# A change to a kernel

A Trainium2 kernel in Tile for eight cores. Each change is traced through the code before it is run; then its result is given, and at the end why.

## The inputs

From the reference program:

~~~python
D_MODEL = 1024
BATCH = 1
SEQ = 256
DEPTH = 2
DEC_BATCH = 1
DEC_SEQ = 1024
PAST_LEN = 256
GRID_W = 64
D_HYENA = 256
D_SCONV = 256
N_HEADS = 8
QK_NOPE = 64
QK_ROPE = 32
QK_DIM = QK_NOPE + QK_ROPE
V_DIM = 64
D_MLA = N_HEADS * V_DIM
D_MIX = D_HYENA + D_SCONV + D_MLA
Q_LORA = 256
KV_LORA = 128
ROPE_THETA = 10000.0
HY_EMB = 33
HY_BANDS = (HY_EMB - 1) // 2
HY_FF = 64
HY_FAST_DECAY = 0.3
HY_SLOW_DECAY = 1.5
HY_TARGET = 1e-2
HY_SHIFT = 0.05
D_FF = ((8 * D_MODEL) // 3 + 255) // 256 * 256
N_IN = 3 * D_HYENA + 3 * D_SCONV + Q_LORA + KV_LORA + QK_ROPE
EPS = 1e-6
Q_BLOCK = 128
kernel_name = 'hybrid_hyena_sconv_mla_diffusion_step'
~~~

The reference program's inputs, by name, type and shape, before any split over the cores:

~~~text
x_prompt: bfloat16 [1, 256, 1024]
x_sample: bfloat16 [1, 1024, 1024]
cache_ckv: bfloat16 [1, 2, 256, 128]
cache_kpe: bfloat16 [1, 2, 256, 32]
c: bfloat16 [1, 1024]
c_ctx: bfloat16 [1024]
w_mod: bfloat16 [2, 1024, 6144]
b_mod: bfloat16 [2, 6144]
g_norm1: bfloat16 [2, 1024]
w_in: bfloat16 [2, 1024, 1952]
hy_conv: bfloat16 [2, 3, 768]
hy_w1: bfloat16 [2, 33, 64]
hy_b1: bfloat16 [2, 64]
hy_freq: bfloat16 [2, 64]
hy_w2: bfloat16 [2, 64, 64]
hy_b2: bfloat16 [2, 64]
hy_w3: bfloat16 [2, 64, 512]
hy_bias: bfloat16 [2, 256]
sc_conv: bfloat16 [2, 3, 256]
g_q: bfloat16 [2, 256]
w_uq: bfloat16 [2, 256, 768]
g_kv: bfloat16 [2, 128]
w_ukv: bfloat16 [2, 128, 1024]
g_qh: bfloat16 [2, 96]
g_kh: bfloat16 [2, 96]
g_grp: bfloat16 [2, 1024]
w_out: bfloat16 [2, 1024, 1024]
g_norm2: bfloat16 [2, 1024]
w_ff_gate: bfloat16 [2, 1024, 2816]
w_ff_up: bfloat16 [2, 1024, 2816]
w_ff_down: bfloat16 [2, 2816, 1024]
~~~

## The kernel

This version passes the check below. Parts that the changes do not touch are left out, as marked.

~~~python
import math
import numpy as np
import ml_dtypes
import concourse.bass as bass
from concourse import mybir
F32 = mybir.dt.float32
BF = mybir.dt.bfloat16
HF = mybir.dt.float16
AF = mybir.ActivationFunctionType
ALU = mybir.AluOpType
AX = mybir.AxisListType
RG = [list(range(8))]
EPS = 1e-6
T = 160
# ... lines 15 to 63 left out
def kernel(tc, ins, outs):
    nc = tc.nc
    V, S, G, PE, SY = nc.vector, nc.scalar, nc.gpsimd, nc.tensor, nc.sync
# ... lines 67 to 83 left out
    wn0, wp0 = wn.copy(), wp.copy()
# ... lines 85 to 94 left out
    with ExitStack() as es:
# ... lines 96 to 109 left out
        def bc(ap, shape):
            return ap.broadcast_to(shape)
# ... lines 112 to 117 left out
        def bulk(out, in_, depth=3, gate=None):
# ... lines 119 to 123 left out
            CHAIN.append(i)
# ... lines 125 to 129 left out
        G.dma_start(out=ident[:], in_=d_id[:, :])
# ... lines 131 to 134 left out
        def load_wm(l):
            ws = []
            for hh in range(2):
                w = fp.tile([128, 8, 384], BF, tag="wmod", name="wmod", bufs=2)
                bulk(w[:], ins["w_mod"][l][:, hh * 384:(hh + 1) * 384].rearrange("(k p) n -> p k n", p=128))
                ws.append(w)
# ... lines 141 to 179 left out
        sgn = cp.tile([128, 1], F32, name="sgn")
        def load_win(l):
            wl = wi.tile([128, 8, 416], BF, tag="winl", name="winl", bufs=1)
            w = wi.tile([128, 8, 1536], BF, tag="win", name="win", bufs=1)
            src = ins["w_in"][l].rearrange("(k p) n -> p k n", p=128)
            def D(o, i):
                SY.dma_start(out=o, in_=i)
            D(wl[:], src[:, :, 1536:1952])
            for a in range(0, 1536, 384):
                D(w[:, :, a:a + 384], src[:, :, a:a + 384])
# ... lines 190 to 193 left out
        G.dma_start(out=vrow[32:44, :], in_=rows(ins["b_mod"][:, :]))
        G.dma_start(out=vrow[0:16, :], in_=rows(ins["g_norm1"][:, :]))
        G.dma_start(out=vrow[16:32, :], in_=rows(ins["g_norm2"][:, :]))
        G.dma_start(out=vrow[44:48, :], in_=rows(ins["g_q"][:, :]))
        G.dma_start(out=vrow[48:50, :], in_=ins["g_kv"][:, :])
        WM0 = load_wm(0)
        SY.dma_start(out=xin[:], in_=ins["x_sample"][0])
        SY.dma_start(out=xinp[:], in_=ins["x_prompt"][0])
        SY.dma_start(out=sgn[:], in_=d_sgn[:, :])
# ... lines 203 to 208 left out
        for l in range(2):
            uq = cp.tile([128, 2, 96], BF, name=f"uq{l}")
            SY.dma_start(out=uq[:], in_=ins["w_uq"][l].rearrange("(k p) n -> p k n", p=128))
            uqs.append(uq)
            w = cp.tile([128, 128], BF, name=f"ukv{l}")
            SY.dma_start(out=w[:], in_=ins["w_ukv"][l])
            wukv.append(w)
# ... lines 216 to 222 left out
        ET = mybir.EngineType
        hand0 = tc.manual_schedule(engines={ET.PE, ET.DVE, ET.Activation})
# ... lines 225 to 230 left out
        ors = cp.tile([128, 2], F32, name="ors")
        G.memset(ors[:], 1.0)
        orr = cp.tile([128, 2], F32, name="orr")
        ones = {}
        for n in (1024, 512, 256, 128):
            ones[n] = cp.tile([128, 128], BF, name=f"ones{n}")
            G.memset(ones[n][:], 1.0 / n)
        epst = {}
        for n in (1, 96, 128, 512):
            epst[n] = cp.tile([128, 1], F32, name=f"eps{n}")
            G.memset(epst[n][:], EPS * n)
        def table_log_exp():
            tc.keep_in_program_order(S.preload_act_table_set("natural_log_exp_and_others"))
        def rstd_of(out, in_, n=1):
            S.activation(out, in_, AF.Ln, bias=epst[n][0:out.shape[0], :])
            S.activation(out, out, AF.Exp, scale=-0.5)
        lat = pp.tile([128, LAT], HF, name="lat")
        G.memset(lat[:, 480:640], 0.0)
        gath = pp.tile([128, 10, LAT], HF, name="gath")
        G.memset(gath[:, 0, 672:704], 0.0)
        G.memset(gath[:, 9, 672:704], 0.0)
        zsend = pp.tile([128, 8, 64], HF, name="zsend")
        zrecv = pp.tile([128, 8, 64], HF, name="zrecv")
# ... lines 254 to 256 left out
        orecv = pp.tile([128, 8, 128], HF, name="orecv")
        KT = pp.tile([97, 1536], HF, name="KT")
        QT = pp.tile([97, 1280], HF, name="QT")
        VA = pp.tile([128, 12, 65], HF, name="VA")
        cT = cp.tile([128, 8, 2], HF, name="cT")
        vec = cp.tile([128, 114], F32, name="vec")
        def cond_rows():
# ... lines 264 to 274 stand in the diff
        mods, Ab = [None, None], [None, None]
        MODP = {}
        def mod_own(l, wm):
            pm = ACC()
            for m in range(6):
                for k in range(8):
                    PE.matmul(pm[:, 2 * m:2 * m + 2], wm[m // 3][:, k, (m % 3) * 128:(m % 3 + 1) * 128], cT[:, k, :], start=(k == 0), stop=(k == 7))
                yield
            MODP[l] = V.tensor_tensor(out=modp[:, l, :].rearrange("p (m g) -> p m g", g=2), in0=pm[:, 0:12].rearrange("p (m g) -> p m g", g=2),
                            in1=bc(vec[:, 102 + 6 * l:108 + 6 * l].unsqueeze(2), [128, 6, 2]), op=ALU.add)
        def mod_gather(l):
            with tc.collective(replica_groups=RG, shared_outs=[modg[:, l]], sems=1) as cc:
                (rv,) = cc.sems
                inc = cc.remote_dma_broadcast_einops(modg[:, l], modp[:, l], remote_sem=rv, repeat="R p f -> S p R f")
                cc.wait_inc(rv, inc, acquire=[modg[:, l]])
            def put():
                mod_put(l)
            return put
        def mod_put(l):
# ... lines 294 to 296 left out
            for i, (si, gi) in enumerate(((1, 0), (4, 16))):
                V.scalar_tensor_tensor(out=ab[:, i], in0=md[:, si], scalar=1.0,
                                       in1=bc(vec[:, gi + 8 * l:gi + 8 * l + 8].unsqueeze(2), [128, 8, 2]), op0=ALU.add, op1=ALU.mult)
# ... lines 300 to 304 left out
        def norm_ms(sq):
# ... lines 306 to 309 left out
            rstd_of(rstd[:], ms[:, 0:T])
            return rstd
        def warm(n):
            p = P()
            for _ in range(n):
                PE.matmul(p[:, 0:128], ones[1024][:], ones[1024][:], start=True, stop=True)
        kfs = []
        def filt_mlp():
            w2f = fp.tile([128, 128], BF, name="w2f")
            prf = fp.tile([128, 3], F32, name="prf")
            G.memset(w2f[:], 0.0)
# ... lines 321 to 325 left out
        def filt_stage(st):
# ... lines 327 to 334 left out
            for a, b in ch:
                p = P()
                PE.matmul(p[:, 0:b - a], lw[:], cur[:, a:b], start=True, stop=True)
                V.tensor_scalar(u[:, a:b], p[:, 0:b - a], prf[:, st:st + 1], prf[:, 2:3], ALU.add, ALU.mult)
            yield
            for a, b in ch:
                V.tensor_scalar(n1[:, a:b], u[:, a:b], MAGIC, -MAGIC, ALU.add, ALU.add)
            for a, b in ch:
                V.tensor_tensor(out=u[:, a:b], in0=u[:, a:b], in1=n1[:, a:b], op=ALU.subtract)
            yield
            for a, b in ch:
                S.activation(hn[:, a:b], u[:, a:b], AF.Sin, scale=2 * math.pi * (1.0 - 1e-6))
        def filt_taps(l):
            hw = fp.tile([128, 10, 2, 32], F32, tag="hw", name="hw")
            q = slice(64 * l, 64 * l + 64)
            for a, n in ((0, 8), (8, 2)):
                p = P()
                for k in range(n):
                    PE.matmul(p[:, k * 64:(k + 1) * 64], FL["h"][q, (a + k) * 128:(a + k + 1) * 128], FL["w3b"][q].rearrange("k h c -> k (h c)"), start=True, stop=True)
                V.tensor_tensor(out=hw[:, a:a + n], in0=p[:, 0:n * 64].rearrange("p (k h c) -> p k h c", k=n, h=2), in1=FL["win"][:, a:a + n], op=ALU.mult)
            pm2 = fp.tile([128, 10, 2, 64], HF, tag="pm2", name="pm2", bufs=2)
            V.tensor_tensor(out=pm2[:, :, 0, 0:32], in0=hw[:, :, 0], in1=hw[:, :, 1], op=ALU.add)
            V.tensor_tensor(out=pm2[:, :, 0, 32:64], in0=hw[:, :, 0], in1=hw[:, :, 1], op=ALU.subtract)
            V.tensor_scalar(pm2[:, :, 1], pm2[:, :, 0], sgn[:], None, ALU.mult)
            return pm2
        def filt_dft(l, pm2):
            kr = cp.tile([128, 5, 2, 32], HF, name=f"kr{l}")
            ki = cp.tile([128, 5, 2, 2, 32], HF, name=f"ki{l}")
            for a, nj, f0, nf, mat in ((0, 8, 0, 4, cs), (8, 2, 4, 1, csp)):
                tmps = []
                for i in range(2):
                    p = P()
                    for f in range(nf):
                        for k in range(nj):
                            PE.matmul(p[:, f * 128:(f + 1) * 128], mat[:, i, k, f * 128:(f + 1) * 128], pm2[:, a + k].rearrange("p b c -> p (b c)"), start=(k == 0), stop=(k == nj - 1))
                        yield
                    t_ = fp.tile([128, 512], F32, tag="kt", name="kt", bufs=2)[:].rearrange("p (f c) -> p f c", f=4)
                    V.tensor_tensor(out=t_[:, 0:nf], in0=p[:, 0:nf * 128].rearrange("p (f c) -> p f c", c=128), in1=FL["rot"][:, f0:f0 + nf, i], op=ALU.mult)
                    tmps.append(t_)
                kk = fp.tile([128, 4, 2, 2, 32], F32, tag="kk", name="kk")
                V.tensor_tensor(out=kk[:, 0:nf].rearrange("p f b h c -> p f (b h c)"), in0=tmps[0][:, 0:nf], in1=tmps[1][:, 0:nf], op=ALU.add)
                for b in range(2):
                    V.scalar_tensor_tensor(out=kr[:, f0:f0 + nf, b], in0=bc(FL["bia"][:, l].unsqueeze(1), [128, nf, 32]), scalar=1.0 / (nf * 256), in1=kk[:, 0:nf, b, 0], op0=ALU.mult, op1=ALU.add)
# ... lines 378 to 403 stand in the diff
        SY.dma_start(out=vrow2[16:52, :], in_=ins["hy_conv"][:, :, :].rearrange("l t (a b) -> (l t a) b", b=128))
        SY.dma_start(out=vrow2[52:64, :], in_=ins["sc_conv"][:, :, :].rearrange("l t (a b) -> (l t a) b", b=128))
        for a in range(0, 1536, 384):
            after(SY.dma_start(out=w0[:, :, a:a + 384], in_=win_src0[:, :, a:a + 384]), tiny)
        ckp = cp.tile([128, 4, 32], BF, name="ckp")
        SY.dma_start(out=ckp[:], in_=ins["cache_kpe"][0].rearrange("l (t p) c -> p (l t) c", p=128))
        ck = fp.tile([128, 4, 128], BF, name="ck")
# ... lines 411 to 415 left out
        warm(40)
        def norm_h(rstd, a, b, early=None):
            h = wk.tile([128, 8, T], HF, tag="h", name="h", bufs=1)
            xn = wk.tile([128, 8, T], HF, tag="xn", name="xn", bufs=1)
            def xmul(q):
                k2 = slice(2 * q, 2 * q + 2)
                V.tensor_tensor(out=xn[:, k2, 0:128], in0=x[:, k2, 0:128], in1=bc(rstd[:, 0:128].unsqueeze(1), [128, 2, 128]), op=ALU.mult)
            V.tensor_tensor(out=xn[:, :, 128:160], in0=x[:, :, 128:160], in1=bc(rstd[:, 128:160].unsqueeze(1), [128, 8, 32]), op=ALU.mult)
# ... lines 424 to 428 left out
            V.tensor_tensor(out=xn[:, :, 128:160], in0=xn[:, :, 128:160], in1=bc(a[:, :, 1:2], [128, 8, 32]), op=ALU.mult)
            V.tensor_tensor(out=h[:, :, 128:160], in0=xn[:, :, 128:160], in1=bc(b[:, :, 1:2], [128, 8, 32]), op=ALU.add)
            for q in range(4):
# ... lines 432 to 434 left out
                V.tensor_scalar(h[:, k, 0:128], xn[:, k, 0:128], a[:, k, 0:1], b[:, k, 0:1], ALU.mult, ALU.add)
                k = 2 * q + 1
                S.activation(h[:, k, 0:128], xn[:, k, 0:128], AF.Identity, scale=a[:, k, 0:1], bias=b[:, k, 0:1])
            return h
        def front_mm(l):
# ... lines 440 to 452 left out
            qv = [p[:, 0:384].rearrange("p (t c) -> p t c", t=4) for p in qb]
            AK = wk.tile([128, 768], F32, tag="mix", name="AK")[:].rearrange("p (t c) -> p t c", t=8)
            jk = wk.tile([128, 3, T], BF, tag="sql", name="jk")[:].rearrange("p a b -> p (a b)")[:, 0:384].rearrange("p (t c) -> p t c", t=4)
            rk = wk.tile([128, 8], F32, tag="qr1", name="rk")
            rq = wk.tile([128, 8], F32, tag="qr0", name="rq")
            for b in range(2):
                S.activation(AK[:, 4 * b:4 * b + 4], kv[b], AF.Square)
                V.tensor_reduce(rk[:, 4 * b:4 * b + 4], AK[:, 4 * b:4 * b + 4], AX.X, ALU.add)
            rstd_of(rk[:], rk[:], 96)
            return kv, qv, vb, AK, jk, rk, rq
        def project_in(l, rstd, WIN):
            wl, W = WIN
            if l == 0:
                h = norm_h(rstd, None, None, early=mod_put0)
            else:
                h = norm_h(rstd, Ab[l][:, 0], mods[l][:, 0])
            hbv = lat[:, 672:704].rearrange("p (k c) -> p k c", c=4)
            V.tensor_copy(hbv[:, :, 0:2], h[:, :, 0:128:127])
            V.tensor_copy(hbv[:, :, 2:4], h[:, :, 128:160:31])
            pl = P()
            pk = P()
            for i in range(3):
                for k in range(8):
# ... lines 476 to 483 stand in the diff
            for i in range(2):
                PE.matmul(msl[:, 0:T], ones[256][:], sql[:, i], start=(i == 0), stop=(i == 1))
            PE.matmul(msl[:, T:2 * T], ones[128][:], sql[:, 2], start=True, stop=True)
            S.copy(lat[0:32, 480:640], pk[0:32, 0:T])
# ... lines 488 to 497 stand in the diff
                                       in1=rl[:, 0 if i < 2 else 1], op0=ALU.mult, op1=ALU.mult)
            with tc.collective(replica_groups=RG, shared_outs=[gath[:]], sems=1) as cc:
                (rv,) = cc.sems
                inc = cc.remote_dma_broadcast_einops(gath[:, 1:9, :], lat[:], remote_sem=rv, repeat="R p f -> S p R f")
                cc.wait_inc(rv, inc, acquire=[gath[:]])
            ub = wk.tile([128, 12, 164], HF, tag="ub", name="ub")
            for g3 in range(4):
                if l == 0 and g3 == 1:
                    gains()
                    cl = context_latents()
                    next(cl)
                    pm2s.append(filt_taps(0))
                if l == 0 and g3 == 2:
                    next(cl)
# ... lines 512 to 531 left out
                def evac(g3=g3, pvw=pvw):
                    S.copy(ub[:, 3 * g3:3 * g3 + 3, 1:129], pvw[:, :, 0:128])
# ... lines 534 to 548 left out
        G.memset(zsend[:], 0.0)
        G.memset(ysend[:], 0.0)
        G.memset(osend[:], 0.0)
        G.memset(KT[96:97, :], 1.0)
        G.memset(VA[:, :, 64:65], 1.0)
        gqk, M1, M2 = [], [], []
        def gains():
            for l in range(2):
                gf = cp.tile([128, 2, 96], F32, name=f"gqk{l}")
# ... lines 558 to 561 left out
                gqk.append(gf)
            V.tensor_scalar(gkv[:], vec[:, 100:102], 128 ** 0.5, None, ALU.mult)
        def rope_tables():
            for l in range(2):
                gf = gqk[l]
                m1 = cp.tile([128, 2, 8, 32], F32, name=f"m1_{l}")
                m2 = cp.tile([128, 2, 8, 32], F32, name=f"m2_{l}")
                for j in (1, 0):
                    G.tensor_tensor(out=m1[:, j], in0=rope[:, :, 0], in1=bc(gf[:, j, 64:96].unsqueeze(1), [128, 8, 32]), op=ALU.mult)
                    for h in range(2):
                        for a in range(2):
                            o = a * 16 + h * 8
                            oo = a * 16 + (1 - h) * 8
                            G.tensor_tensor(out=m2[:, j, :, o:o + 8], in0=rope[:, :, 1, o:o + 8],
                                            in1=bc(gf[:, j, 64 + oo:72 + oo].unsqueeze(1), [128, 8, 8]), op=ALU.mult)
                M1.append(m1)
                M2.append(m2)
        gkv = cp.tile([128, 2], F32, name="gkv")
        cxT = cp.tile([128, 4, 128], HF, name="cxT")
        def context_latents():
            sqc = fp.tile([128, 1280], F32, tag="fu", name="sqc")[:, 0:512].rearrange("p (t c) -> p t c", t=4)
            S.activation(sqc, ck[:], AF.Square)
            rsc = fp.tile([128, 4], F32, name="rsc")
            V.tensor_reduce(rsc[:], sqc, AX.X, ALU.add)
            rstd_of(rsc[:], rsc[:], 128)
            cn = fp.tile([128, 4, 128], HF, name="cn")
            V.tensor_tensor(out=cn[:], in0=ck[:], in1=bc(rsc[:].unsqueeze(2), [128, 4, 128]), op=ALU.mult)
            yield
# ... lines 590 to 592 left out
            for l in range(2):
                S.activation(cxT[:, 2 * l:2 * l + 2], ptc[:, l * 256:(l + 1) * 256].rearrange("p (t c) -> p t c", t=2), AF.Copy, scale=gkv[:, l:l + 1])
            yield
        def plain_norm(src, n, l, js, name):
# ... lines 597 to 599 left out
            S.activation(a[:, 0:n], src, AF.Square)
            V.tensor_reduce(r[:, 0:n], a[:, 0:n], AX.X, ALU.add)
            rstd_of(r[:, 0:n], r[:, 0:n], 96)
            V.tensor_tensor(out=a[:, 0:n], in0=src, in1=bc(r[:, 0:n].unsqueeze(2), [128, n, 96]), op=ALU.mult)
            for i, j in enumerate(js):
                V.tensor_tensor(out=o[:, 2 * i:2 * i + 2], in0=a[:, 2 * i:2 * i + 2], in1=bc(gqk[l][:, j].unsqueeze(1), [128, 2, 96]), op=ALU.mult)
            return o
        def context_keys(l):
# ... lines 608 to 613 left out
            S.copy(VA[:, 10:12, 0:64], pm[:, 192:320].rearrange("p (t c) -> p t c", t=2))
            def put():
                pt = PH()
                for i in range(2):
                    PE.transpose(pt[0:96, i * 128:(i + 1) * 128], o[:, i, :], ident16[:])
                S.copy(KT[0:96, 1280:1536], pt[0:96, 0:256])
# ... lines 620 to 625 left out
        def conv(dst, src, base, tile_i, stride, E=None):
# ... lines 627 to 630 left out
            E.tensor_scalar(dst, src[:, 0:162], wv(0), None, ALU.mult)
            E.scalar_tensor_tensor(out=dst, in0=src[:, 1:163], scalar=wv(1), in1=dst, op0=ALU.mult, op1=ALU.add)
            E.scalar_tensor_tensor(out=dst, in0=src[:, 2:164], scalar=wv(2), in1=dst, op0=ALU.mult, op1=ALU.add)
        def front(l, open_wa, banks, ub, edges):
            puts = [edges(0)]
            kv, qv, vb, AK, jk, rk, rq, evac = banks
            AQ = wk.tile([128, 2, T], F32, tag="rl", name="AQ")[:].rearrange("p a b -> p (a b)")[:, 0:256].rearrange("p (t c) -> p t c", t=8)
            OK = wk.tile([128, 8, T], HF, tag="ymix", name="OK")[:].rearrange("p a b -> p (a b)")[:, 0:768].rearrange("p (t c) -> p t c", t=8)
            OQ = wk.tile([128, 8, T], HF, tag="xn", name="OQ", bufs=1)[:].rearrange("p a b -> p (a b)")[:, 0:768].rearrange("p (t c) -> p t c", t=8)
            cv = wk.tile([128, 6, 162], HF, tag="cv", name="cv")
            gt = wk.tile([128, 2, 162], HF, tag="scv", name="gt")
            zz = wk.tile([128, 2, 162], HF, tag="zz", name="zz")
            for t_ in range(4):
                S.activation(jk[:, t_ % 4], qv[t_ // 4][:, t_ % 4], AF.Square, accum_out=rq[:, t_:t_ + 1])
            for b in range(2):
                V.tensor_tensor(out=AK[:, 4 * b:4 * b + 4], in0=kv[b], in1=bc(rk[:, 4 * b:4 * b + 4].unsqueeze(2), [128, 4, 96]), op=ALU.mult)
# ... lines 647 to 654 stand in the diff
                else:
                    tt = wk.tile([128, 8, T], HF, tag="h", name="qt", bufs=1)[:].rearrange("p a b -> p (a b)").bitcast(F32)
                t1, t2 = (tt[:, 256 * i:256 * i + 256].rearrange("p (t c) -> p t c", t=8) for i in range(2))
                G.tensor_tensor(out=t1, in0=a, in1=M1[l][:, j], op=ALU.mult)
                xs_ = a.rearrange("p t (a h i) -> p t a h i", a=2, h=2)
                ts_ = t2.rearrange("p t (a h i) -> p t a h i", a=2, h=2)
                ms_ = M2[l][:, j].rearrange("p t (a h i) -> p t a h i", a=2, h=2)
                for h in range(2):
                    V.tensor_tensor(out=ts_[:, :, :, h], in0=xs_[:, :, :, 1 - h], in1=ms_[:, :, :, h], op=ALU.mult)
                if j:
                    V.tensor_tensor(out=o[:, :, 0:64], in0=AK[:, :, 0:64], in1=bc(gqk[l][:, 1, 0:64].unsqueeze(1), [128, 8, 64]), op=ALU.mult)
                V.tensor_tensor(out=o[:, :, 64:96], in0=t1, in1=t2, op=ALU.add)
            def qk_put(src, dst):
                for t0 in (0, 4):
                    pt = PH()
                    for i in range(4):
                        PE.transpose(pt[0:96, i * 128:(i + 1) * 128], src[:, t0 + i, :], ident16[:])
                    (V.tensor_copy if t0 == 4 else S.copy)(dst[0:96, t0 * 128:(t0 + 4) * 128], pt[0:96, 0:512])
            def pool_tap(tap):
                c = 48 + 18 * l + tap * 6 + 4
                wv2 = bc(vec[:, c:c + 2].unsqueeze(2), [128, 2, 162])
                dst = cv[:, 4:6] if tap == 0 else gt[:]
                G.tensor_tensor(out=dst, in0=ub[:, 4:6, tap:tap + 162], in1=wv2, op=ALU.mult)
                if tap:
                    G.tensor_tensor(out=cv[:, 4:6], in0=cv[:, 4:6], in1=gt[:], op=ALU.add)
# ... lines 680 to 685 stand in the diff
            puts[0]()
            evac()
            pool_tap(0)
            pool_tap(1)
            pool_tap(2)
            conv(cv[:, 2], ub[:, 2], 48 + 18 * l, 2, 6)
            conv(cv[:, 3], ub[:, 3], 48 + 18 * l, 3, 6)
            edges(1)()
            S.copy(VA[:, 0:8, 0:64], vb[:, 0:512].rearrange("p (t c) -> p t c", t=8))
            wa = open_wa()
            zp4 = wa.tile([128, 2, 128], HF, tag="zp4", name="zp4")
            glp = wa.tile([128, 5, 256], HF, tag="glp", name="glp")
            for b_ in (2, 3, 0, 1):
                G.tensor_copy(glp[:, b_].rearrange("p (r t) -> p r t", r=8), gath[:, 1:9, b_ * T + 128:b_ * T + 160])
            G.tensor_copy(glp[:, 4].rearrange("p (r t) -> p r t", r=8), gath[:, 1:9, 640:672])
            def hyena_in():
                V.tensor_tensor(out=zz[:], in0=cv[:, 2:4], in1=cv[:, 4:6], op=ALU.mult)
                for j in range(2):
                    V.tensor_copy(zp4[:, j].rearrange("p (r t) -> p r t", r=4), bc(zz[:, j, 130:162].unsqueeze(1), [128, 4, 32]))
                yield
# ... lines 706 to 709 left out
                S.copy(zsend[:, :, 0:32], pz[:, 0:256].rearrange("p (s c) -> p s c", s=8))
                S.activation(zsend[:, :, 32:64], pzp[:, 0:256].rearrange("p (s c) -> p s c", s=8), AF.Copy, scale=mskt[:])
                with tc.collective(replica_groups=RG, shared_outs=[zrecv[:]], sems=1) as cc:
                    (rv,) = cc.sems
                    inc = cc.remote_dma_broadcast_einops(zrecv[:], zsend[:], remote_sem=rv, rearrange="R p S f -> S p R f")
                    cc.wait_inc(rv, inc, acquire=[zrecv[:]])
                yield
            return wa, cv, hyena_in, glp
        def prompt_qkv(l, wa, glp):
            pm = P()
            for i in range(2):
                c = slice(i * 128, (i + 1) * 128)
                PE.matmul(pm[:, i * 96:i * 96 + 64], glp[:, 2, c], wukv[l][:, 0:64], start=True, stop=True)
                PE.matmul(pm[:, i * 96 + 64:i * 96 + 96], glp[0:32, 3, c], ident[0:32, 0:32], start=True, stop=True)
                for k in range(2):
                    PE.matmul(pm[:, 192 + i * 96:288 + i * 96], glp[:, k, c], uqs[l][:, k, :], start=(k == 0), stop=(k == 1))
                PE.matmul(pm[:, 384 + i * 64:448 + i * 64], glp[:, 2, c], wukv[l][:, 64:128], start=True, stop=True)
            o = wk.tile([128, 8, T], HF, tag="ymix", name="pno")[:].rearrange("p a b -> p (a b)")[:, 0:384].rearrange("p (t c) -> p t c", t=4)
# ... lines 728 to 748 stand in the diff
            mx = wa.tile([128, 4, 3], F32, tag="mx", name="mx", bufs=3)
            nm = wa.tile([128, 4], HF, tag="nm", name="nm", bufs=3)
            spans = [(0, 512), (512, 1024), (1280, 1536)] if half < 2 else [(1024, 1280)]
            n = 0
            for i, qt in enumerate(qts):
                for j, (a, b) in enumerate(spans):
                    p = P()
                    PE.matmul(p[:, 0:b - a], QT[0:96, qt * 128:(qt + 1) * 128], KT[0:96, a:b], start=True, stop=True)
                    V.tensor_reduce(mx[:, i, j:j + 1], p[:, 0:b - a], AX.X, ALU.max)
                    for g in fill.get(n, ()):
                        next(g, None)
                    n += 1
            V.tensor_reduce(nm[:, 0:nq], mx[:, 0:nq, 0:len(spans)], AX.X, ALU.max, negate=True)
            def put():
                pr_ = P()
                for i in range(nq):
                    PE.matmul(pr_[96:97, i * 128:(i + 1) * 128], nm[:, i:i + 1], ident[:], start=True, stop=True)
                q0 = qts[0] * 128
                S.copy(QT[96:97, q0:q0 + nq * 128], pr_[96:97, 0:nq * 128])
                yield
            return put()
        def attend(half, wa):
            q0 = 512 * half
            if half < 2:
# ... lines 773 to 779 left out
                for ki, t_ in enumerate(ks):
                    p = P()
                    PE.matmul(p[:, 0:512], KT[0:97, t_ * 128:(t_ + 1) * 128], QT[0:97, q0:q0 + 512], start=True, stop=True)
                    pt_ = wa.tile([128, 512], HF, tag="pt", name="pt", bufs=4)
                    S.activation(pt_[:], p[:, 0:512], AF.Exp)
                    pend.append((ki, t_, pt_))
                    if len(pend) > 3:
                        pv()
                    yield
                while pend:
                    pv()
                yield
                ov = o[:, 0:260].rearrange("p (s c) -> p s c", s=4)
                rec = wa.tile([128, 4, 1], F32, tag="rec", name="rec", bufs=2)
                V.reciprocal(rec[:], ov[:, :, 64:65])
                V.tensor_tensor(out=osend[:, 4 * half:4 * half + 4, 0:64], in0=ov[:, :, 0:64], in1=bc(rec[:], [128, 4, 64]), op=ALU.mult)
                return
            pts = []
            for t_ in (8, 9):
                p = P()
                PE.matmul(p[:, 0:256], KT[0:97, t_ * 128:(t_ + 1) * 128], QT[0:97, q0:q0 + 256], start=True, stop=True)
                pt_ = wa.tile([128, 256], HF, tag="pt2", name="pt2", bufs=2)
                S.activation(pt_[:, 0:256], p[:, 0:256], AF.Exp)
                pts.append((pt_, t_))
                yield
            for hh in range(2):
                o = ACC()
                for i in range(4):
                    s_ = 4 * hh + i
                    for ki, (pt_, t_) in enumerate(pts):
                        PE.matmul(o[0:32, i * 65:(i + 1) * 65], pt_[:, s_ * 32:(s_ + 1) * 32], VA[:, t_, :], start=(ki == 0), stop=(ki == 1))
                ov = o[0:32, 0:260].rearrange("p (s c) -> p s c", s=4)
                rec = wa.tile([128, 4, 1], F32, tag="rec", name="rec", bufs=2)
                V.reciprocal(rec[0:32], ov[:, :, 64:65])
# ... lines 814 to 821 stand in the diff
                for f in range(n):
                    for i in range(2):
                        for k in range(8):
                            lt = mat[:, i, k if n == 4 else k // 4, f * 128:(f + 1) * 128]
                            PE.matmul(p[:, (2 * f + i) * 64:(2 * f + i + 1) * 64], lt, zx[:, k, pr_i], start=(k == 0), stop=(k == 7))
                    yield
        def long_conv_mul(l, wa, banks, Ys):
            kr, ki = kfs[l]
            for pr_i, (f0, n) in enumerate(((0, 4), (4, 1))):
                zv = banks[pr_i][:, 0:n * 128].rearrange("p (f i c) -> p f i c", f=n, i=2)
                A_ = wa.tile([128, 512], F32, tag="hyA", name="hyA", bufs=1)[:, 0:512].rearrange("p (f i c) -> p f i c", f=4, i=2)
                B_ = wa.tile([128, 512], F32, tag="hyB", name="hyB", bufs=1)[:, 0:512].rearrange("p (f i c) -> p f i c", f=4, i=2)
# ... lines 834 to 836 left out
                Y = wa.tile([128, 4, 2, 64], HF, tag="hyY", name="hyY", bufs=2)
                for i in range(2):
                    V.tensor_tensor(out=Y[:, 0:n, i], in0=A_[:, 0:n, i], in1=B_[:, 0:n, 1 - i], op=ALU.add)
                Ys.append(Y)
                yield
        def long_conv_out(l, wa, Ys):
            for pr_i, (n, mat) in enumerate(((4, cs), (1, csp))):
# ... lines 844 to 846 left out
                for t_ in range(8):
                    idx = 0
                    for f in range(n):
                        for i in range(2):
                            if t_ == 4 and f == 0 and i == 0:
                                yield
# ... lines 853 to 860 left out
                yb = wa.tile([128, 8, 32], F32, tag="yb", name="yb")
                S.activation(yb[0:m], pvw[:, :, 1], AF.Copy, scale=sgn[0:m, :])
                V.tensor_tensor(out=ysend[0:m, :, oc:oc + 32], in0=pvw[:, :, 0], in1=yb[0:m], op=ALU.add)
                yield
        def pool_conv(dst, src, base, stride, tmp):
            for tap in range(3):
                c = base + tap * stride
                w = bc(vec[:, c:c + 2].unsqueeze(2), [128, 2, 162])
                G.tensor_tensor(out=tmp if tap else dst, in0=src[:, :, tap:tap + 162], in1=w, op=ALU.mult)
                if tap:
                    G.tensor_tensor(out=dst, in0=dst, in1=tmp, op=ALU.add)
        def short_conv(l, ub, cv, res):
# ... lines 873 to 875 left out
            G.tensor_tensor(out=pc_[:], in0=ub[:, 8:10], in1=ub[:, 10:12], op=ALU.mult)
            sc = wk.tile([128, 2, 162], HF, tag="scv", name="scv")
            pool_conv(sc[:], pc_[:], 84 + 6 * l, 2, tmp)
            yield
            mix = wk.tile([128, 768], F32, tag="mix", name="mix")[:, 0:4 * T].rearrange("p (a t) -> p a t", a=4)
            for c0, c1, uo in ((0, 128, 0), (128, 160, 130)):
                G.tensor_tensor(out=mix[:, 2:4, c0:c1], in0=sc[:, :, uo:uo + c1 - c0], in1=ub[:, 6:8, uo + 1:uo + 1 + c1 - c0], op=ALU.mult)
# ... lines 883 to 885 left out
            def grp_norm_a(j):
                V.tensor_tensor(out=sqm[:, 2 * j:2 * j + 2], in0=mix[:, 2 * j:2 * j + 2], in1=mix[:, 2 * j:2 * j + 2], op=ALU.mult)
                msg = P()
                for i in range(2):
                    PE.matmul(msg[:, 0:T], ones[256][:], sqm[:, 2 * j + i], start=(i == 0), stop=(i == 1))
                rg = rgs[j] = wk.tile([128, T], F32, tag="rstd", name="rg", bufs=2)
                rstd_of(rg[:], msg[:, 0:T])
            def grp_norm_b(j):
                rg = rgs[j]
                for i in range(2):
                    c = 32 + 8 * l + 2 * j + i
                    V.scalar_tensor_tensor(out=ymix[:, 2 * j + i], in0=mix[:, 2 * j + i], scalar=vec[:, c:c + 1], in1=rg[:], op0=ALU.mult, op1=ALU.mult)
            res.extend([ymix, mix, grp_norm_a, grp_norm_b])
            yield
        def final_quarter(q):
# ... lines 901 to 903 left out
            S.copy(fs[:, q], pf[:, 0:256])
# ... lines 905 to 909 left out
        for l in range(2):
# ... lines 911 to 913 left out
            else:
# ... lines 915 to 917 left out
                with tc.manual_schedule(engines={ET.PE, ET.DVE, ET.Activation}):
                    ub, edges, banks = project_in(1, norm_ms(sq), WIN)
            if l == 0:
                later_loads()
                WM1 = load_wm(1)
            hand = tc.manual_schedule(engines={ET.PE, ET.DVE, ET.Activation, ET.Pool})
            hand.__enter__()
            wa_es = ExitStack()
            def open_wa():
                wi_es.close()
# ... lines 928 to 968 stand in the diff
                (rv,) = cc.sems
# ... lines 970 to 985 stand in the diff
            yc = wa.tile([128, 2, 256], HF, tag="yc", name="yc")
            V.tensor_copy(yc[:, 0].rearrange("p (r c) -> p r c", r=8), yrecv[:, :, 0:32])
            V.tensor_copy(yc[0:32, 1].rearrange("p (r c) -> p r c", r=8), yrecv[0:32, :, 32:64])
            for j in range(2):
                PE.transpose(py[:, j * T:j * T + 128], yc[:, 0, j * 128:(j + 1) * 128], ident16[:])
                PE.transpose(py[:, j * T + 128:(j + 1) * T], yc[0:32, 1, j * 128:(j + 1) * 128], ident16[0:32, 0:32])
# ... lines 992 to 999 stand in the diff
                pass
            with tc.collective(replica_groups=RG, shared_outs=[orecv[:]], sems=1) as cc:
# ... lines 1002 to 1009 stand in the diff
                fes.close()
                wf = es.enter_context(tc.sbuf_pool(name="ffw", bufs=1, reuse_waits="tile"))
            wo = wf.tile([128, 8, 1024], BF, tag="wo", name="wo", bufs=1)
            for i in range(2):
                bulk(wo[:, 4 * i:4 * i + 4], ins["w_out"][l][512 * i:512 * i + 512].rearrange("(k p) n -> p k n", p=128), gate=GATE[l])
            GU, WD = [], []
            for g in range(11):
# ... lines 1017 to 1020 left out
                D(w[:, :, 1], ins["w_ff_up"][l][:, c].rearrange("(k p) n -> p k n", p=128))
                GU.append(w)
                w = wf.tile([128, 2, 1024], BF, tag="wd", name="wd", bufs=4)
                D(w[:], ins["w_ff_down"][l][c, :].rearrange("(k p) n -> p k n", p=128))
                WD.append(w)
            accs = [ACC(), ACC(), ACC()]
            def acc_of(m):
                return accs[m % 3][:, (m // 3) * T:(m // 3 + 1) * T]
# ... lines 1029 to 1042 stand in the diff
                PE.transpose(po[:, j * T + 128:(j + 1) * T], on[0:32, 1, j * 128:(j + 1) * 128], ident16[0:32, 0:32])
            for j in range(4):
                c = 8 * l + 4 + j
                if j % 2:
                    V.tensor_scalar(ymix[:, 4 + j], po[:, j * T:(j + 1) * T], gat[:, c:c + 1], None, ALU.mult)
                else:
                    S.activation(ymix[:, 4 + j], po[:, j * T:(j + 1) * T], AF.Copy, scale=gat[:, c:c + 1])
            hand.__exit__(None, None, None)
            sq = squares_new()
            for m in range(8):
                for k in (4, 5, 6, 7):
                    PE.matmul(acc_of(m), wo[:, k, m * 128:(m + 1) * 128], ymix[:, k], start=False, stop=(k == 7), skip_group_check=True)
                for c0, c1, g in GR:
                    V.scalar_tensor_tensor(out=x[:, m, c0:c1], in0=acc_of(m)[:, c0:c1], scalar=md[:, 2, m, g:g + 1], in1=x[:, m, c0:c1], op0=ALU.mult, op1=ALU.add)
                S.activation(sq[:, m], x[:, m], AF.Square)
# ... lines 1058 to 1071 left out
            for g in range(11):
# ... lines 1073 to 1081 left out
                ffa.append(a_)
# ... lines 1083 to 1091 left out
            if l == 0:
                table_log_exp()
                mod_gather(1)()
# ... lines 1095 to 1100 left out
            for m in range(8):
# ... lines 1102 to 1105 left out
                for c0, c1, g in GR:
                    V.scalar_tensor_tensor(out=dst[:, m, c0:c1], in0=acc_of(m)[:, c0:c1], scalar=md[:, 5, m, g:g + 1], in1=x[:, m, c0:c1], op0=ALU.mult, op1=ALU.add)
                if l == 0:
                    S.activation(sq[:, m], x[:, m], AF.Square)
# ... lines 1110 to 1125 left out
~~~

## The check

Each version is built for the chip and then run in the instruction-level simulator with its race detector on. The run must end, and the outputs must be finite and agree with the reference within bounds. A version can fail by a data race, a semaphore race, a deadlock, NaN or inf, wrong values, a read of memory that it has not written, or a refusal by the build. The simulator fills memory that was never written with NaN and refuses most reads of bytes that still belong to an earlier tile. Tile gives a tile its slot at its first write; tiles of one tag take their slots in the order in which the code first writes them, while other ready work may be reordered; a deadlock over slots is found when the kernel is built.

## Change 1, to the kernel above

~~~diff
--- before.py
+++ after.py
@@ -264,11 +264,13 @@
             pc = PH()
             PE.transpose(pc[:, 0:16], csl[:], ident16[0:16, 0:16])
             V.tensor_copy(cT[:].rearrange("p k g -> p g k"), pc[:, 0:16].rearrange("p (g k) -> p g k", g=2))
+            yield
             pv = PB()
             PE.transpose(pv[:, 0:50], vrow[:, :], ident[0:50, 0:50])
             V.tensor_copy(vec[:, 0:32], pv[:, 0:32])
             V.tensor_copy(vec[:, 102:114], pv[:, 32:44])
             V.tensor_copy(vec[:, 96:102], pv[:, 44:50])
+            yield
         gat = cp.tile([128, 16], F32, name="gat")
         modp = cp.tile([128, 2, 12], F32, name="modp")
         modg = cp.tile([128, 2, 8, 12], F32, name="modg")
@@ -378,26 +380,30 @@
                     for i in range(2):
                         G.tensor_scalar(ki[:, f0:f0 + nf, i, b], kk[:, 0:nf, b, 1], 1.0 if i != b else -1.0, None, ALU.mult)
             kfs.append((kr, ki))
-        cond_rows()
+        cr = cond_rows()
+        next(cr)
         filt_mlp()
         st0 = filt_stage(0)
         next(st0)
+        next(cr)
         next(st0)
+        warm(24)
         for _ in st0:
             pass
         pxs, pxp = PB(), PB()
         for k in range(8):
             PE.transpose(pxs[:, k * 128:(k + 1) * 128], xin[:, k * 128:(k + 1) * 128], ident[:])
             PE.transpose(pxp[:, k * 32:(k + 1) * 32], xinp[:, k * 128:(k + 1) * 128], ident[0:32, 0:32])
-        for _ in mod_own(0, WM0):
-            pass
-        mod_put0 = mod_gather(0)
         V.tensor_copy(x[:, :, 0:128], pxs[:].rearrange("p (k t) -> p k t", k=8))
         V.tensor_copy(x[:, :, 128:160], pxp[:, 0:256].rearrange("p (k t) -> p k t", k=8))
         for q in range(2):
             S.activation(sq[:, 4 * q:4 * q + 4], x[:, 4 * q:4 * q + 4], AF.Square)
+        for _ in mod_own(0, WM0):
+            pass
+        mod_put0 = mod_gather(0)
         st1 = filt_stage(1)
-        next(st1)
+        for _ in st1:
+            pass
         table_log_exp()
         tiny = SY.dma_start(out=vrow2[0:16, :], in_=rows(ins["g_grp"][:, :]))
         after(tiny, MODP[0])
@@ -476,8 +482,6 @@
                     PE.matmul(pl[:, i * T:(i + 1) * T], wl[:, k, i * 128:(i + 1) * 128], h[:, k, :], start=(k == 0), stop=(k == 7))
             for k in range(8):
                 PE.matmul(pk[0:32, 0:T], wl[:, k, 384:416], h[:, k, :], start=(k == 0), stop=(k == 7))
-            if l == 0:
-                next(st1)
             sql = wk.tile([128, 3, T], BF, tag="sql", name="sql")
             S.activation(sql[:].rearrange("p a b -> p (a b)"), pl[:, 0:480], AF.Square)
             msl = P()
@@ -488,10 +492,6 @@
             S.copy(lat[:, 640:672], pl[:, 448:480])
             rl = wk.tile([128, 2, T], F32, tag="rl", name="rl")
             rstd_of(rl[:].rearrange("p a b -> p (a b)"), msl[:, 0:2 * T])
-            if l == 0:
-                for _ in st1:
-                    pass
-                table_log_exp()
             for i in range(3):
                 gcol = 96 + 2 * l + i if i < 2 else 100 + l
                 GATE[l] = V.scalar_tensor_tensor(out=lat[:, i * T:(i + 1) * T], in0=pl[:, i * T:(i + 1) * T], scalar=vec[:, gcol:gcol + 1],
@@ -647,8 +647,6 @@
             for t_ in range(4, 8):
                 S.activation(jk[:, t_ % 4], qv[t_ // 4][:, t_ % 4], AF.Square, accum_out=rq[:, t_:t_ + 1])
             rstd_of(rq[:], rq[:], 96)
-            for t_ in range(8):
-                S.activation(OQ[:, t_, 0:64], qv[t_ // 4][:, t_ % 4, 0:64], AF.Copy, scale=rq[:, t_:t_ + 1])
             def rope(j, a, o):
                 if j:
                     tt = squares_new()[:].rearrange("p a b -> p (a b)").bitcast(F32)
@@ -680,6 +678,8 @@
             rope(1, AK[:, :, 64:96], OK)
             for b in range(2):
                 V.tensor_tensor(out=AQ[:, 4 * b:4 * b + 4], in0=qv[b][:, :, 64:96], in1=bc(rq[:, 4 * b:4 * b + 4].unsqueeze(2), [128, 4, 32]), op=ALU.mult)
+            for t_ in range(8):
+                S.activation(OQ[:, t_, 0:64], qv[t_ // 4][:, t_ % 4, 0:64], AF.Copy, scale=rq[:, t_:t_ + 1])
             rope(0, AQ, OQ)
             qk_put(OK, KT)
             qk_put(OQ, QT)
@@ -728,21 +728,20 @@
             a = wk.tile([128, 768], F32, tag="mix", name="pna")[:, 0:384].rearrange("p (t c) -> p t c", t=4)
             r = wk.tile([128, 4], F32, tag="pnr", name="pnr")
             src = pm[:, 0:384].rearrange("p (t c) -> p t c", t=4)
-            S.activation(a, src, AF.Square)
+            for i in range(4):
+                S.activation(a[:, i], src[:, i], AF.Square, accum_out=r[:, i:i + 1])
             S.copy(VA[:, 8:10, 0:64], pm[:, 384:512].rearrange("p (t c) -> p t c", t=2))
-            yield
-            V.tensor_reduce(r[:], a, AX.X, ALU.add)
             rstd_of(r[:], r[:], 96)
-            yield
-            V.tensor_tensor(out=a, in0=src, in1=bc(r[:].unsqueeze(2), [128, 4, 96]), op=ALU.mult)
+            for i in range(4):
+                S.activation(a[:, i], src[:, i], AF.Copy, scale=r[:, i:i + 1])
             for i, j in enumerate((1, 0)):
-                V.tensor_tensor(out=o[:, 2 * i:2 * i + 2], in0=a[:, 2 * i:2 * i + 2], in1=bc(gqk[l][:, j].unsqueeze(1), [128, 2, 96]), op=ALU.mult)
+                G.tensor_tensor(out=o[:, 2 * i:2 * i + 2], in0=a[:, 2 * i:2 * i + 2], in1=bc(gqk[l][:, j].unsqueeze(1), [128, 2, 96]), op=ALU.mult)
             yield
             pt = PH()
             for i in range(4):
                 PE.transpose(pt[0:96, i * 128:(i + 1) * 128], o[:, i, :], ident16[:])
-            V.tensor_copy(KT[0:96, 1024:1280], pt[0:96, 0:256])
-            V.tensor_copy(QT[0:96, 1024:1280], pt[0:96, 256:512])
+            S.copy(KT[0:96, 1024:1280], pt[0:96, 0:256])
+            S.copy(QT[0:96, 1024:1280], pt[0:96, 256:512])
         def scores_max(half, wa, fill):
             qts = [4 * half + i for i in range(4)] if half < 2 else [8, 9]
             nq = len(qts)
@@ -814,8 +813,8 @@
                 V.tensor_tensor(out=osend[0:32, 4 * hh:4 * hh + 4, 64:128], in0=ov[:, :, 0:64], in1=bc(rec[0:32], [32, 4, 64]), op=ALU.mult)
         def long_conv_in(l, wa, banks):
             zx = wa.tile([128, 1024], HF, tag="zx", name="zx")[:].rearrange("p (r a c) -> p r a c", r=8, a=2)
-            V.tensor_copy(zx[:, :, :, 0:32], zrecv[:].rearrange("p r (a c) -> p r a c", a=2))
-            V.tensor_scalar(zx[:, :, :, 32:64], zrecv[:].rearrange("p r (a c) -> p r a c", a=2), sgn[:], None, ALU.mult)
+            S.copy(zx[:, :, :, 0:32], zrecv[:].rearrange("p r (a c) -> p r a c", a=2))
+            S.activation(zx[:, :, :, 32:64], zrecv[:].rearrange("p r (a c) -> p r a c", a=2), AF.Copy, scale=sgn[:])
             yield
             for pr_i, (n, mat) in enumerate(((4, cs), (1, csp))):
                 p = banks[pr_i] = (ACC if pr_i == 0 else P)()
@@ -928,41 +927,46 @@
                 return wa_es.enter_context(tc.sbuf_pool(name=f"attn{l}", bufs=1, side="right", reuse_waits="tile"))
             wa, cv, hyena_in, glp = front(l, open_wa, banks, ub, edges)
             hand.__exit__(None, None, None)
-            hand = tc.manual_schedule(engines={ET.PE, ET.DVE, ET.Activation})
+            hand = tc.manual_schedule(engines={ET.PE, ET.DVE, ET.Activation, ET.Pool})
             hand.__enter__()
             hy = hyena_in()
             if l == 0:
                 d0, mo = filt_dft(0, pm2_0), mod_own(1, WM1)
                 fa = {n: [d0] for n in range(12)}
-                fa[1] = [hy]
-                fa[3] = [hy]
+                for n in range(6, 12):
+                    fa[n].append(mo)
             else:
-                fa = {1: [hy], 3: [hy]}
+                fa = {n: [] for n in range(12)}
+            fa[5] = [hy]
+            fa[7].append(hy)
             put0 = scores_max(0, wa, fa)
             res = []
             scg = short_conv(l, ub, cv, res)
-            next(scg)
             banks, Ys = {}, []
             lci, pq, at0 = long_conv_in(l, wa, banks), prompt_qkv(l, wa, glp), attend(0, wa)
             mul = long_conv_mul(l, wa, banks, Ys)
             lco = long_conv_out(l, wa, Ys)
             fb = {n: [] for n in range(12)}
-            for n, gs in {0: [pq], 1: [], 2: [put0, pq, lci], 3: [lci], 4: [lci, at0, pq], 5: [lci, at0], 6: [lci, at0], 7: [lci, at0],
-                          8: [mul, at0, pq], 9: [mul, at0], 10: [at0], 11: [lco, at0]}.items():
+            for n, gs in {0: [pq], 2: [put0, scg], 3: [lci, at0], 4: [lci, at0, pq], 5: [lci, at0], 6: [lci, at0], 7: [lci, at0],
+                          8: [lci, at0], 9: [mul, at0], 10: [mul, at0], 11: [at0]}.items():
                 fb[n].extend(gs)
             if l == 0:
                 fb[0].append(d0)
-                fb[1].append(d0)
+                fb[1].extend([d0, d0])
+            if l == 0:
+                for _ in mo:
+                    pass
             put1 = scores_max(1, wa, fb)
-            next(scg)
-            for _ in range(2):
-                next(lco)
-                next(at0)
-            put2 = scores_max(2, wa, {})
-            next(put1)
             if l == 0:
                 for _ in d0:
                     pass
+            next(lco)
+            next(at0)
+            put2 = scores_max(2, wa, {})
+            next(put1)
+            next(lco)
+            for _ in at0:
+                pass
             for _ in lco:
                 pass
             with tc.collective(replica_groups=RG, shared_outs=[yrecv[:]], sems=1) as cc:
@@ -970,16 +974,15 @@
                 inc = cc.remote_dma_broadcast_einops(yrecv[:], ysend[:], remote_sem=rv, rearrange="R p S f -> S p R f")
                 cc.wait_inc(rv, inc, acquire=[yrecv[:]])
             next(put2)
-            for _ in at0:
-                pass
+            next(scg)
             ymix, mix, grp_norm_a, grp_norm_b = res
-            if l == 0:
-                for _ in mo:
-                    pass
-                d1 = filt_dft(1, filt_taps(1))
+            grp_norm_a(1)
             at1, at2 = attend(1, wa), attend(2, wa)
             for _ in range(10):
                 next(at1)
+            grp_norm_b(1)
+            if l == 0:
+                d1 = filt_dft(1, filt_taps(1))
             next(at2)
             next(at2)
             py = PH()
@@ -992,8 +995,6 @@
             pyv = py[:, 0:2 * T].rearrange("p (j t) -> p j t", j=2)
             V.tensor_tensor(out=mix[:, 0:2, 0:128], in0=pyv[:, :, 0:128], in1=cv[:, 0:2, 0:128], op=ALU.mult)
             V.tensor_tensor(out=mix[:, 0:2, 128:160], in0=pyv[:, :, 128:160], in1=cv[:, 0:2, 130:162], op=ALU.mult)
-            grp_norm_a(1)
-            grp_norm_a(0)
             for _ in at1:
                 pass
             for _ in at2:
@@ -1002,8 +1003,21 @@
                 (rv,) = cc.sems
                 inc = cc.remote_dma_broadcast_einops(orecv[:], osend[:], remote_sem=rv, rearrange="R p S f -> S p R f")
                 cc.wait_inc(rv, inc, acquire=[orecv[:]])
-            grp_norm_b(1)
+            on = wa.tile([128, 1024], HF, tag="zx", name="on")[:].rearrange("p (i c) -> p i c", i=2)
+            def own_attn_norm():
+                osq = wa.tile([128, 512], F32, tag="hyA", name="osq", bufs=1)[:, 0:512].rearrange("p (r c) -> p r c", r=8)
+                osp = wa.tile([128, 512], F32, tag="hyB", name="osp", bufs=1)[0:32, 0:512].rearrange("p (r c) -> p r c", r=8)
+                S.activation(osq, orecv[:, :, 0:64], AF.Square, accum_out=ors[:, 0:1])
+                V.scalar_tensor_tensor(out=osp, in0=orecv[0:32, :, 64:128], scalar=1.0, in1=orecv[0:32, :, 64:128], op0=ALU.mult, op1=ALU.mult, accum_out=ors[0:32, 1:2])
+                rstd_of(orr[:], ors[:], 512)
+                V.tensor_scalar(on[:, 0].rearrange("p (r c) -> p r c", r=8), orecv[:, :, 0:64], orr[:, 0:1], None, ALU.mult)
+                V.tensor_scalar(on[0:32, 1].rearrange("p (r c) -> p r c", r=8), orecv[0:32, :, 64:128], orr[0:32, 1:2], None, ALU.mult)
+            grp_norm_a(0)
             grp_norm_b(0)
+            if l == 0:
+                for _ in range(5):
+                    next(d1)
+            own_attn_norm()
             if l == 0:
                 for _ in d1:
                     pass
@@ -1029,14 +1043,6 @@
             for k in (2, 3, 0, 1):
                 for m in range(8):
                     PE.matmul(acc_of(m), wo[:, k, m * 128:(m + 1) * 128], ymix[:, k], start=(k == 2 and m < 3), stop=False, skip_group_check=True)
-            on = wa.tile([128, 1024], HF, tag="zx", name="on")[:].rearrange("p (i c) -> p i c", i=2)
-            osq = wa.tile([128, 512], F32, tag="hyA", name="osq", bufs=1)[:, 0:512].rearrange("p (r c) -> p r c", r=8)
-            osp = wa.tile([128, 512], F32, tag="hyB", name="osp", bufs=1)[0:32, 0:512].rearrange("p (r c) -> p r c", r=8)
-            S.activation(osq, orecv[:, :, 0:64], AF.Square, accum_out=ors[:, 0:1])
-            V.scalar_tensor_tensor(out=osp, in0=orecv[0:32, :, 64:128], scalar=1.0, in1=orecv[0:32, :, 64:128], op0=ALU.mult, op1=ALU.mult, accum_out=ors[0:32, 1:2])
-            rstd_of(orr[:], ors[:], 512)
-            V.tensor_scalar(on[:, 0].rearrange("p (r c) -> p r c", r=8), orecv[:, :, 0:64], orr[:, 0:1], None, ALU.mult)
-            V.tensor_scalar(on[0:32, 1].rearrange("p (r c) -> p r c", r=8), orecv[0:32, :, 64:128], orr[0:32, 1:2], None, ALU.mult)
             po = PH()
             for j in range(4):
                 PE.transpose(po[:, j * T:j * T + 128], on[:, 0, j * 128:(j + 1) * 128], ident16[:])
~~~

### Trace

1. The diff, in order.
   - `cond_rows` becomes a generator with two yields (PH bank to `cT`, PB bank to `vec`).
   - The prologue steps it twice, adds `warm(24)`, moves `mod_own(0)` after the squares, and drains `st1` there.
   - `project_in` loses its two `st1` pieces and one `table_log_exp`.
   - `front` moves the eight `OQ[..., 0:64]` writes below `AQ`.
   - `prompt_qkv` moves work to ScalarE and GpSimd and drops two yields.
   - `long_conv_in` builds `zx` on ScalarE.
   - The body puts Pool under manual order and changes the schedules `fa` and `fb` and the drains of `d0`, `mo`, `at0`, `lco`, `scg`, `d1`.
   - `grp_norm_a(1)`, `grp_norm_b(1)` and the attention norm (`on`, `osq`, `osp`; tags zx, hyA, hyB) move earlier; `grp_norm_a(0)` moves later.

2. `cond_rows`. The first `next(cr)` writes `cT`. The second writes `vec[:, 0:32]`, `102:114` and `96:102`. Is `vec` read between them? The printed stage code uses `prf`, `lw` and `cur`; part of `filt_mlp` is left out. `mod_own(0)` reads `vec[:, 102:108]` and `cT` after both calls. `pv` is evacuated before `pxs, pxp = PB(), PB()`. No printed read comes early.

3. `warm(24)` writes one P tile that nothing reads, with `start=True` each time. Its operand `ones[1024]` is memset above, so nothing uninitialised enters.

4. `st1`. The generator runs its matmul, range reduction and Sin straight through after `mod_own(0)`, then `table_log_exp()` runs. The first Ln/Exp of `project_in` follows. `filt_taps(0)` reads `FL["h"]` in `g3 == 1`, later still. `tiny` is placed after `MODP[0]`, which `mod_own(0)` has set. The tag "fu" is next taken by `sqc`, after the drain.

5. `OQ`. Does moving the writes cross another user of tag "xn"? Between the old and new positions come `rope(1)` (squares tag), and `AQ` (tag rl). Neither is xn. `rq` is complete after `rstd_of(rq[:], rq[:], 96)`. ScalarE and VectorE both read the `qv` banks; the Trainium skill's PSUM page says even two engines' reads of one bank × quadrant collide, but Tile's dependencies separate two engines on one bank of a tensor. `qk_put(OQ, QT)` comes after columns 0:64 and 64:96 are both written.

6. `prompt_qkv`. Four Square activations write `a[:, i]` and `r[:, i:i+1]`; all four columns of `r` exist before `rstd_of`. Four Copy activations scale by `r[:, i:i+1]`, a [128,1] operand. The GpSimd multiplies read `a` and `gqk`, both SBUF, and write `o` in SBUF, so PSUM stays out of GpSimd's reach. `o[:, 0:4]` is filled by i = 0, 1. ScalarE now evacuates `pt`. One yield remains: `fb[0]` runs the first part and `fb[4]` the second. `KT` and `QT` columns 1024:1280 are needed by `scores_max(2)`, after `fb`. `next(g, None)` absorbs the end of the generator.

7. `fa`, 12 slots (4 query tiles × 3 spans). For l = 0, `fa[5] = [hy]` replaces `d0`, and `fa[7]` is [d0, mo, hy]. `hy` is stepped twice: first `zz` and `zp4`, then `zsend` and the collective into `zrecv`. `filt_dft` has 2·4 + 2·1 = 10 yields; `d0` is stepped at eleven slots, so the eleventh appends `kfs`. `mo` takes six steps at 6..11, matching its six m values; the loop before `scores_max(1)` runs the add into `modp[:, 1]`. That frees its ACC bank before `at0` and `lci` ask for theirs. WM1 is requested before the manual block. For l = 1 the lists are empty apart from `hy` twice.

8. `fb`. `lci` has 1 + 4 + 1 = 6 yields and is stepped at 3, 4, 5, 6, 7, 8. Step 3 writes `zx` from `zrecv`, already waited for; step 4 does frequency 0; step 8 fills `banks[1]`. `mul` at 9 reads `banks[0]` and at 10 `banks[1]`, giving two `Ys`. The order is exact. `kfs[0]` exists since slot 11 of `fa`; `kfs[1]` comes from `d1`, drained in layer 0.

9. `at0`. `put0` writes `QT[96:97, 0:512]` at `fb[2]`; `at0` first reads `QT[0:97, 0:512]` at `fb[3]`. It takes nine steps in slots 3..11, one more by `next(at0)`, and is drained. The `pt` tag has 4 slots; `pend` reaches four, then `pv()` consumes one before the next allocation, so the different stepping does not add a fifth. `osend` is complete before its collective.

10. `lco` begins after `put1`, with both `Ys` present. It has two mid-loop yields and two end yields; two steps and a drain finish it before `ysend` is sent. Which bank it takes is in left-out lines. At that point `banks[0]` and `mo`'s ACC have been consumed, leaving `at0`'s; `accs` shows at least three ACC banks.

11. `scg`. The first step at `fb[2]` does the GpSimd taps; `hyena_in` has read `cv` by then. The second step, after `next(put2)`, writes `mix[:, 2:4]` and fills `res`, and only then is `res` unpacked. Tag "mix" was last `pna`, read by GpSimd at `fb[0]`; tag "ymix" was last `pno`, transposed at `fb[4]`. Both are released in earlier code.

12. Group norms. `grp_norm_a(1)` uses `mix[:, 2:4]`, written just before. `grp_norm_b(1)` reads `rgs[1]`. `grp_norm_a(0)` follows both `mix[:, 0:2]` multiplies. Tag "rstd" has 2 slots and now holds one at a time.

13. Attention norm. `on` takes tag zx after `zx`'s last matmul in `lci`; `osq` and `osp` take hyA and hyB after `mul`. `orecv` has been acquired by `cc.wait_inc`. `on` stays in `wa`, and the transposes into `po` still read it. Five steps of `d1` fit its ten yields; its open P tile is untouched by `own_attn_norm`, which takes no PSUM. `d1` is drained before `fes.close()`.

14. Pool in manual order: can in-order GpSimd close a cycle? Its printed compute work is `d0`'s `ki`, the prompt multiplies, the short convolution and `d1`'s `ki`. Each depends on instructions earlier in program order, and PE, VectorE and ScalarE follow the same order. In each collective the send precedes the wait, alike on all cores. How the builder places collectives, and which queue `bulk` uses, is left out; no printed line forms a cycle.

15. Weighing. The riskiest new accesses are `mul` on `banks[1]`, closed by `lci` at slot 8 before slot 10, and `mix[:, 2:4]` in `grp_norm_a(1)`, closed by the `next(scg)` above it. No fault follows from the printed lines; a slot cycle in unseen lines is the remaining risk. The forecast is that the version passes.

Verdict before the run: it passes the check (chance of passing: 82 in 100).

### Result

The version passed the check.

## Why change 1 passed

A near version read memory that it had not written, or went out of bounds:

~~~text
concourse.bass_interp.WorkerFailure: Worker process crashed during simulation: 1 (exit code 1), 2 (exit code 1), 3 (exit code 1), 4 (exit code 1), 5 (exit code 1), 6 (exit code 1), 7 (exit code 1), 8 (exit code 1)
Worker 1 raised RuntimeError: Attempt to read data for sbuf tensor modp_221 (id: 60) accessed memory that's uninitialized
(The other workers' errors are in this exception's `raised`, and on stderr.)
~~~

From that version to this one:

~~~diff
--- before.py
+++ after.py
@@ -954,5 +954,11 @@
                 fb[0].append(d0)
                 fb[1].extend([d0, d0])
+            if l == 0:
+                for _ in mo:
+                    pass
             put1 = scores_max(1, wa, fb)
+            if l == 0:
+                for _ in d0:
+                    pass
             next(lco)
             next(at0)
~~~

The narrowest place is the last resume of `mod_own(1, WM1)`. The generator yields once after each of its six `m` values, and its only write to `modp`, `V.tensor_tensor(out=modp[:, l, :]...`, stands after the loop. `for n in range(6, 12): fa[n].append(mo)` gives six steps, which end at the sixth yield with the matmuls done and `modp[:, 1]` still unwritten. A seventh resume is needed.

The passing version supplies it with `for _ in mo: pass` before `scores_max(1, wa, fb)`. Later `mod_gather(1)()` broadcasts `modp[:, l]`.

The near version lacks that drain, and the change had removed the old one after `next(put2)`. Its message names `modp_221` as uninitialized. The message does not name the reading instruction; the broadcast in `mod_gather(1)` is the likely one, since `mod_own(0, WM0)` is fully drained and writes only the layer 0 half.

The other added loop, `for _ in d0: pass`, does nothing. `filt_dft` has 8 + 2 = 10 yields, and eleven of the `fa` slots step `d0` (all but 5), so the eleventh step already ends it.

The deciding rule comes from the code (a Python generator's tail runs only on the next resume) and from the message: here the checker refused a read of unwritten bytes.

On a chip. No chip run of this version is shown, and a pass in the simulator leaves that open.

The trace in hindsight. The forecast was right. Step 7 decided it: it matched six steps of `mo` to six `m` values and saw that the loop before `scores_max(1)` "runs the add into `modp[:, 1]`". It did not name the reader, `mod_gather(1)`, and step 15 did not list this drain among the riskiest accesses. No step's conclusion is false, but step 8's "already waited for" is loose: `cc.wait_inc` executes nothing itself, and the later read of `zrecv` that builds `zx` is what waits for the count. Steps 2, 4, 5, 10 and 14 leaned on left-out lines: the rest of `filt_mlp`, the tags behind `filt_stage` and `squares_new`, the bank `lco` takes, and the placing of collectives. The pass settles those doubts for the simulator's check only: no slot cycle at build and no early read or race was reported there.

To carry over. When a generator is rescheduled by counted steps, count its yields and check whether a write follows the last one; if so, find the extra resume or drain that runs it before the first read of that buffer.
